# Decoder layer with latent attention, spatial gating and routed experts

A Trainium2 kernel in raw Bass, and a series of changes to it. Each change is traced through the code, then its result is given.

The kernel runs a sequence of blocks, each with one program per engine: input projection, attention operands, attention, output and router, experts, and a final combination. In the input projection the tensor engine transposes each of the eight 128-token tiles of x through PSUM banks 6 and 7; the scalar engine copies bank 6 and the vector engine copies bank 7 into m.xT. The tensor engine then multiplies m.xT by the scaled m.w_in into banks 0 to 2 or 3 to 5 by turns, and the normalised latents of each tile are transposed back through bank 6, from where latentT_copy takes them. Semaphores placed by hand order the engines against each other, and the class Chain makes an engine wait for the completion of each of its own steps. DMA queues load weights, gains and biases and raise a semaphore by 16 per transfer.

## The inputs

The reference program's inputs, by name, type and shape:

~~~text
x: float32 [1, 1024, 1024]
p: float32 [1, 1, 1024, 256]
positions: int32 [1, 1024]
attn_pre_g: float32 [1, 1024]
w_in: float32 [1, 1024, 1440]
q_norm_g: float32 [1, 256]
w_uq: float32 [1, 256, 8, 96]
kv_norm_g: float32 [1, 128]
w_ukv: float32 [1, 128, 8, 128]
sg_norm_g: float32 [1, 8, 64]
w_spatial: float32 [1, 8, 128, 128]
b_spatial: float32 [1, 8, 128]
mla_out_g: float32 [1, 512]
sg_out_g: float32 [1, 512]
w_out: float32 [1, 1024, 1024]
attn_post_g: float32 [1, 1024]
ffn_pre_g: float32 [1, 1024]
w_router: float32 [1, 1024, 32]
b_router: float32 [1, 32]
w_gate_up: float32 [1, 32, 1024, 2048]
b_gate_up: float32 [1, 32, 2048]
w_down: float32 [1, 32, 1024, 1024]
b_down: float32 [1, 32, 1024]
ffn_post_g: float32 [1, 1024]
w_ple_gate: float32 [1, 1024, 1024]
b_ple_gate: float32 [1, 1024]
w_ple_proj: float32 [1, 256, 1024]
ple_norm_g: float32 [1, 1024]
~~~

## The kernel

This version passes the check below. Parts that the changes do not touch are left out, as marked.

~~~python
from contextlib import ExitStack
import numpy as np
import concourse.bass as bass
from concourse import mybir
ALU = mybir.AluOpType
ACT = mybir.ActivationFunctionType
AX = mybir.AxisListType
F32 = mybir.dt.float32
F32R = mybir.dt.float32r
I32 = mybir.dt.int32
U32 = mybir.dt.uint32
P = 128
D = 1024
SEQ = 1024
T = SEQ // P
KD = D // P
H = 8
NOPE, ROPE, VH = 64, 32, 64
HR = ROPE // 2
QK = NOPE + ROPE
QL, KVL = 256, 128
QC = QL // P
A_COLS = QL + KVL + ROPE
SGW = 512
IN_COLS = A_COLS + 2 * SGW
HC = SGW // H
E = 32
TOPK = 4
F = 1024
KF = F // P
DP = 256
KP = DP // P
EPS = 1e-6
SCALE = float(QK) ** -0.5
LIMIT, ALPHA = 7.0, 1.702
TILE_ORDER = (0, 2, 4, 6, 7, 5, 3, 1)
THETA = 10000.0
NEG = -3.0e38
TWO_PI = 2 * np.pi
PI_A = 6.28125
PI_B = float(TWO_PI - PI_A)
ROUND = 1.5 * 2.0 ** 23
R_MAX = 3.1415925
CT = 320
CH = -(-CT // P)
REGION = -(-SEQ // CT) * CT
MORE = TOPK * SEQ // (CT + 1)
MAX_ITEMS = E + MORE
TAB = MAX_ITEMS + 1
WIDTHS = (128, 136, 144, 160, 176, 200, 256, 320)
EMPTY = 1 << 20
N_UNITS = 12
GU_UNITS = 8
RAW = 6
Y_BANKS = (0, 1, 4)
class Chain:
    def __init__(self, m, eng, own):
        self.eng, self.own, self.count = eng, own, m.count
    def __call__(self, ins, signal=None):
        s = self.own if signal is None else signal
        self.count[s.name] = self.count.get(s.name, 0) + 1
        ins.then_inc(s, 1)
        self.eng.wait_ge(s, self.count[s.name])
class Buffers:
    def __init__(self, nc, ctx):
        def sb(name, shape, dt=F32):
            return ctx.enter_context(nc.sbuf_tensor(name, shape, dt))
        self.sem = lambda name: ctx.enter_context(nc.semaphore(name))
# ... lines 69 to 74 left out
        self.h_rows = nc.dram_tensor("h_rows", [SEQ, D], F32).ap()
        self.choice_list = nc.dram_tensor("choice_list", [E * REGION, 2], I32).ap()
        self.y_choices = nc.dram_tensor("y_choices", [SEQ * TOPK, D], F32).ap()
        self.ps = ctx.enter_context(nc.psum_tensor("ps", [P, 8, 512], F32))
# ... lines 79 to 103 left out
        self.items = sb("items", [1, 3 * TAB + 1], I32)
        self.bias_cols = sb("bias_cols", [P, 2 * KF + KD, E])
        self.bias_now = sb("bias_now", [P, 2 * KF + KD])
        self.idx_next = sb("idx_next", [P, CH, 2], I32)
        self.idx_now = sb("idx_now", [P, CH, 2], I32)
        self.mix_s = self.stat[:, 128:128 + 2 * T]
        self.g_x, self.g_q, self.g_kv = self.gains[:, 0:8], self.gains[:, 8:10], self.gains[:, 10:11]
        self.g_mix = self.gains[:, 11:19]
    def open_early(self, nc, ctx):
        ring = ctx.enter_context(nc.sbuf_tensor("ring", [P, 24576], F32))
        work = ctx.enter_context(nc.sbuf_tensor("work", [P, 16384], F32))
# ... lines 115 to 129 left out
        self.w_out = ring[:, 12288:20480].rearrange("p (k n) -> p k n", k=KD)
        self.o_sb = ring[:, 20480:24576].rearrange("p (t c) -> p t c", t=T)
        self.post_g = ring[:, 0:1024]
        self.ffn_g = ring[:, 1024:2048]
# ... lines 134 to 147 left out
    def bank(self, i, rows=P):
        return self.ps[0:rows, i, :]
def columns(vector, k):
    return vector.rearrange("l (k p) -> p (l k)", k=k)
def on_all(vector):
    return vector.rearrange("l n -> (l n)").partition_broadcast(P)
def rope(v, step, x1, x2, cos, sin, tmp, signal=None):
    step(v.tensor_tensor(tmp[0], x1, cos, ALU.mult))
    step(v.tensor_tensor(tmp[1], x2, sin, ALU.mult))
    step(v.tensor_tensor(tmp[2], x2, cos, ALU.mult))
    step(v.tensor_tensor(tmp[3], x1, sin, ALU.mult))
    step(v.tensor_tensor(x1, tmp[0], tmp[1], ALU.subtract))
    step(v.tensor_tensor(x2, tmp[2], tmp[3], ALU.add), signal)
def input_projection(nc, m, x, positions, attn_pre_g, w_in, q_norm_g, w_uq, kv_norm_g, w_ukv, sg_norm_g, b_spatial,
                     mla_out_g, sg_out_g, b_router, b_gate_up, b_down):
    with ExitStack() as ctx:
        sem = m.sem
        x_loaded = m.x_loaded
        biases_loaded = sem("biases_loaded")
        gain_loaded = sem("gain_loaded")
        small_loaded = sem("small_loaded")
        w_in_loaded = [sem(f"w_in_loaded{k}") for k in range(KD // 2)]
        w_mid_loaded = sem("w_mid_loaded")
        consts_ready = sem("consts_ready")
        w_in_act = sem("w_in_act")
        w_in_dve = sem("w_in_dve")
        biasT_psum = sem("biasT_psum")
        biasT_copied = sem("biasT_copied")
        xT_psum = sem("xT_psum")
        xT_act = sem("xT_act")
        xT_dve = sem("xT_dve")
        root_x = sem("root_x")
        rstd_x = sem("rstd_x")
        angles = sem("angles")
        sines = sem("sines")
# ... lines 183 to 191 left out
        latentT_psum = sem("latentT_psum")
        latentT_copied = sem("latentT_copied")
        block = ctx.enter_context(nc.Block())
        bgu_rows = m.work[0:E, 8192:8192 + 2 * F]
        bd_rows = m.work[0:E, 8192 + 2 * F:8192 + 2 * F + D]
        ms = m.stat[:, T:2 * T]
        lat = m.stat[:, 2 * T:4 * T].rearrange("p (t c) -> p t c", t=T)
        sgs = m.stat[:, 32:32 + T * H].rearrange("p (t h) -> p t h", t=T)
        v_squares = m.ring[:, 18688:18688 + SGW]
        eps = m.eps[:, :]
        n_bias = 2 * KF + KD
        @block.sync
        def _(sp):
            x_t = x.rearrange("b (t p) d -> p (b t) d", p=P)
            wi = w_in.rearrange("l (k p) n -> p (l k) n", p=P)
            for t in range(T):
                sp.dma_start(m.x_sb[:, t, :], x_t[:, t, :]).then_inc(x_loaded[t], 16)
                if t == 1:
                    sp.dma_start(bgu_rows, b_gate_up.rearrange("l e n -> (l e) n")).then_inc(biases_loaded, 16)
                    sp.dma_start(bd_rows, b_down.rearrange("l e n -> (l e) n")).then_inc(biases_loaded, 16)
                    for k in range(0, KD, 2):
                        sp.dma_start(m.w_in[:, k:k + 2, :], wi[:, k:k + 2, :]).then_inc(w_in_loaded[k // 2], 16)
            sp.dma_start(m.sg_g, on_all(sg_norm_g.rearrange("l h c -> l (h c)"))).then_inc(w_mid_loaded, 16)
            sp.dma_start(m.w_uq, w_uq.rearrange("l (k p) h c -> p (l k) (h c)", p=P)).then_inc(w_mid_loaded, 16)
            sp.dma_start(m.w_ukv, w_ukv.rearrange("l p h c -> (l p) h c")).then_inc(w_mid_loaded, 16)
        @block.gpsimd
        def _(pool):
            g = nc.gpsimd
            step = Chain(m, pool, m.pool_step)
            pool.dma_start(m.g_x, columns(attn_pre_g, KD)).then_inc(gain_loaded, 16)
            pool.dma_start(m.posi[:, :], positions.rearrange("b (t p) -> p (b t)", p=P)).then_inc(small_loaded, 16)
            pool.dma_start(m.g_q, columns(q_norm_g, QC)).then_inc(small_loaded, 16)
            pool.dma_start(m.g_kv, columns(kv_norm_g, 1)).then_inc(small_loaded, 16)
            pool.dma_start(m.g_mix[:, 0:4], columns(mla_out_g, 4)).then_inc(small_loaded, 16)
            pool.dma_start(m.g_mix[:, 4:8], columns(sg_out_g, 4)).then_inc(small_loaded, 16)
            pool.dma_start(m.b_sp[:, :], b_spatial.rearrange("l h t -> t (l h)")).then_inc(small_loaded, 16)
            pool.dma_start(m.b_r[:, :], on_all(b_router)).then_inc(small_loaded, 16)
            step(g.memset(m.eps[:, :], EPS))
            step(g.memset(m.ident[:, :], 0.0))
            step(g.affine_select(out=m.ident[:, :], in_=m.ident[:, :], compare_op=ALU.not_equal, fill=1.0, base=0,
                                 pattern=[[-1, P]], channel_multiplier=1), consts_ready)
            inv = (np.float32(1.0) / np.power(np.float32(THETA), np.arange(0, ROPE, 2, dtype=np.float32)
                                              / np.float32(ROPE))).astype(np.float32)
            for i in range(HR):
                step(g.memset(m.invf[:, i:i + 1], float(inv[i])), consts_ready)
            step(g.memset(m.causal[:, :], 0.0))
            step(g.affine_select(out=m.causal[:, :], in_=m.causal[:, :], compare_op=ALU.is_ge, fill=NEG, base=0,
                                 pattern=[[-1, P]], channel_multiplier=1))
            step(g.memset(m.ones[:, :], 1.0))
            step(g.affine_select(out=m.before[:, :], in_=m.ones[:, :], compare_op=ALU.is_gt, fill=0.0, base=0,
                                 pattern=[[1, P]], channel_multiplier=-1))
            step(g.iota(m.choice_ids[:, :, :, 0], pattern=[[P, T], [0, TOPK]], base=0, channel_multiplier=1))
            step(g.iota(m.choice_ids[:, :, :, 1], pattern=[[P * TOPK, T], [1, TOPK]], base=0,
                        channel_multiplier=TOPK))
            step(g.memset(m.idx_next[:, :, :], EMPTY))
            pool.wait_ge(small_loaded, 7 * 16)
            pool.wait_ge(w_mid_loaded, 3 * 16)
            for k in range(QC):
                step(g.tensor_scalar(m.w_uq[:, k, :], m.w_uq[:, k, :], m.g_q[:, k:k + 1], None, ALU.mult))
            step(g.tensor_scalar(m.w_ukv, m.w_ukv, m.g_kv, None, ALU.mult))
        @block.scalar
        def _(act):
            s = nc.scalar
            step = Chain(m, act, m.act_step)
            def prepare_x(t):
                act.wait_ge(x_loaded[t], 16)
                step(s.activation(m.junk[:, :], m.x_sb[:, t, :], ACT.Square, accum_out=ms[:, t:t + 1]))
                step(s.activation(ms[:, t:t + 1], ms[:, t:t + 1], ACT.Sqrt, scale=1.0 / D, bias=eps), root_x)
                act.wait_ge(xT_psum, t + 1)
                step(s.activation(m.xT[:, 0:4, t * P:(t + 1) * P], m.bank(6).rearrange(
                    "p (k s) -> p k s", k=4), ACT.Copy), xT_act)
            act.wait_ge(consts_ready, 1)
            prepare_x(0)
            act.wait_ge(gain_loaded, 16)
            for k in range(1, KD, 2):
                act.wait_ge(w_in_loaded[k // 2], 16)
                step(s.activation(m.w_in[:, k, :], m.w_in[:, k, :], ACT.Copy, scale=m.g_x[:, k:k + 1]), w_in_act)
            act.wait_ge(angles, 1)
            step(s.activation(m.sinb[:, :, :], m.rtmp[0][:, :, :], ACT.Sin))
            step(s.activation(m.cosb[:, :, :], m.rtmp[0][:, :, :], ACT.Sin, scale=0.5), sines)
            act.wait_ge(biasT_psum, 2)
            for t in range(T):
                if t + 1 < T:
                    prepare_x(t + 1)
                act.wait_ge(rstd_x, t + 1)
                act.wait_ge(z_psum, t + 1)
                b = 3 * (t % 2)
                step(s.activation(m.v_sg[:, t, :], m.bank(b + 2), ACT.Gelu_apprx_tanh, scale=ms[:, t:t + 1]), z_gated)
                step(s.activation(m.u_sg[:, t, :], m.bank(b + 1), ACT.Gelu_apprx_tanh, scale=ms[:, t:t + 1]), z_gated)
                if t >= 1:
                    act.wait_ge(v_squared, t)
# ... lines 283 to 289 left out
        def _(dve):
            v = nc.vector
            step = Chain(m, dve, m.dve_step)
            def prepare_x(t):
                dve.wait_ge(root_x, t + 1)
                step(v.reciprocal(ms[:, t:t + 1], ms[:, t:t + 1]), rstd_x)
                dve.wait_ge(xT_psum, t + 1)
                step(v.tensor_copy(m.xT[:, 4:8, t * P:(t + 1) * P], m.bank(7).rearrange(
                    "p (k s) -> p k s", k=4)), xT_dve)
            prepare_x(0)
            for i in range(2):
                dve.wait_ge(biasT_psum, i + 1)
                n = min(16, n_bias - 16 * i)
                step(v.tensor_copy(m.bias_cols[:, 16 * i:16 * i + n, :], m.bank(6 + i)[:, 0:n * E].rearrange(
                    "p (c e) -> p c e", e=E)), biasT_copied)
            dve.wait_ge(gain_loaded, 16)
            for k in range(0, KD, 2):
                dve.wait_ge(w_in_loaded[k // 2], 16)
                step(v.tensor_scalar(m.w_in[:, k, :], m.w_in[:, k, :], m.g_x[:, k:k + 1], None, ALU.mult), w_in_dve)
            dve.wait_ge(small_loaded, 7 * 16)
            dve.wait_ge(consts_ready, 1 + HR)
            step(v.tensor_copy(m.posf[:, :], m.posi[:, :]))
            r0, r1 = m.rtmp[0][:, :, :], m.rtmp[1][:, :, :]
            wide = [P, T, HR]
            step(v.tensor_tensor(r0, m.posf[:, :].unsqueeze(2).broadcast_to(wide),
                                 m.invf[:, :].unsqueeze(1).broadcast_to(wide), ALU.mult))
            step(v.tensor_scalar(r1, r0, float(1.0 / TWO_PI), ROUND, ALU.mult, ALU.add))
            step(v.tensor_scalar(r1, r1, ROUND, None, ALU.subtract))
            step(v.scalar_tensor_tensor(r0, r1, -PI_A, r0, ALU.mult, ALU.add))
            step(v.scalar_tensor_tensor(r0, r1, -PI_B, r0, ALU.mult, ALU.add))
            step(v.tensor_scalar(r0, r0, R_MAX, -R_MAX, ALU.min, ALU.max), angles)
            dve.wait_ge(sines, 1)
            step(v.tensor_tensor(m.cosb[:, :, :], m.cosb[:, :, :], m.cosb[:, :, :], ALU.mult))
            step(v.tensor_scalar(m.cosb[:, :, :], m.cosb[:, :, :], -2.0, 1.0, ALU.mult, ALU.add))
            dve.wait_ge(w_mid_loaded, 3 * 16)
            def latentT_copy(t):
                dve.wait_ge(latentT_psum, t + 1)
                tok = slice(t * P, (t + 1) * P)
                b = m.bank(6)
                step(v.tensor_copy(m.cqT[:, :, tok], b[:, 0:QL].rearrange("p (k s) -> p k s", k=QC)))
                step(v.tensor_copy(m.ckvT[:, tok], b[:, QL:QL + P]))
                step(v.tensor_copy(m.krT[NOPE:QK, tok], b[NOPE:QK, QL + P:QL + 2 * P]), latentT_copied)
            for t in range(T):
                if t + 1 < T:
                    prepare_x(t + 1)
                dve.wait_ge(z_psum, t + 1)
                step(v.tensor_scalar(m.za[:, t, :], m.bank(3 * (t % 2))[:, 0:A_COLS], ms[:, t:t + 1], None, ALU.mult),
                     z_latent)
                for a, b, c in ((0, QL, 0), (QL, QL + KVL, 1)):
                    step(v.tensor_tensor_reduce(out=m.small_row[:, 0:b - a], in0=m.za[:, t, a:b], in1=m.za[:, t, a:b],
                                                scale=1.0, scalar=0.0, op0=ALU.mult, op1=ALU.add,
                                                accum_out=lat[:, t, c:c + 1]), latent_squares if c else None)
                rope(v, step, m.za[:, t, QL + KVL:QL + KVL + HR], m.za[:, t, QL + KVL + HR:A_COLS], m.cosb[:, t, :],
                     m.sinb[:, t, :], [r[:, t, :] for r in m.rtmp])
# ... lines 344 to 346 left out
                dve.wait_ge(root_latent, t + 1)
                step(v.reciprocal(lat[:, t, :], lat[:, t, :]))
                step(v.tensor_scalar(m.za[:, t, 0:QL], m.za[:, t, 0:QL], lat[:, t, 0:1], None, ALU.mult))
                step(v.tensor_scalar(m.za[:, t, QL:QL + KVL], m.za[:, t, QL:QL + KVL], lat[:, t, 1:2], None,
                                     ALU.mult), latent_ready)
                dve.wait_ge(v_root, t + 1)
                step(v.reciprocal(sgs[:, t, :], sgs[:, t, :]))
                grouped = m.v_sg[:, t, :].rearrange("p (h c) -> p h c", h=H)
                step(v.tensor_tensor(grouped, grouped, sgs[:, t, :].unsqueeze(2).broadcast_to([P, H, HC]), ALU.mult))
                step(v.tensor_tensor(m.v_sg[:, t, :], m.v_sg[:, t, :], m.sg_g, ALU.mult))
                if t >= 1:
                    latentT_copy(t - 1)
            latentT_copy(T - 1)
        @block.tensor
        def _(pe):
            mm, tr = nc.tensor.matmul, nc.tensor.transpose
            pe.wait_ge(consts_ready, 1)
            def transpose_biases(i):
                pe.wait_ge(biases_loaded, 32)
                for c in range(16 * i, min(16 * i + 16, n_bias)):
                    last = tr(m.bank(6 + i)[:, (c - 16 * i) * E:(c - 16 * i + 1) * E],
                              m.work[0:E, 8192 + c * P:8192 + (c + 1) * P], m.ident[0:E, 0:E])
                last.then_inc(biasT_psum, 1)
            def transpose_x(t):
                pe.wait_ge(x_loaded[t], 16)
                if t == 1:
                    pe.wait_ge(biasT_copied, 2)
                if t >= 3:
                    pe.wait_ge(latentT_copied, t - 2)
                for k in range(KD):
                    last = tr(m.bank(6 + k // 4)[:, (k % 4) * P:(k % 4 + 1) * P],
                              m.x_sb[:, t, k * P:(k + 1) * P], m.ident[:, :])
                last.then_inc(xT_psum, 1)
            transpose_x(0)
            pe.wait_ge(xT_act, 1)
            pe.wait_ge(xT_dve, 1)
            for i in range(2):
                transpose_biases(i)
            def transpose_latents(t):
                pe.wait_ge(latent_ready, t + 1)
                pe.wait_ge(xT_act, min(t + 3, T))
                if t >= 1:
                    pe.wait_ge(latentT_copied, t)
                b = m.bank(6)
                for i in range(3):
                    tr(b[:, i * P:(i + 1) * P], m.za[:, t, i * P:(i + 1) * P], m.ident[:, :])
                tr(b[0:QK, 3 * P:4 * P], m.za[:, t, A_COLS - QK:A_COLS], m.ident[:, :]).then_inc(latentT_psum, 1)
            for t in range(T):
                if t >= 2:
                    pe.wait_ge(z_latent, t - 1)
                    pe.wait_ge(z_gated, 2 * (t - 1))
                pe.wait_ge(xT_act, t + 1)
                pe.wait_ge(xT_dve, t + 1)
                for k in range(KD):
                    if t == 0:
                        pe.wait_ge(w_in_act if k % 2 else w_in_dve, k // 2 + 1)
                    if k == KD // 2 and t + 1 < T:
                        transpose_x(t + 1)
                    if t >= 1 and k == KD - 1:
                        transpose_latents(t - 1)
                    for j, (a, b) in enumerate(((0, A_COLS), (A_COLS, A_COLS + SGW), (A_COLS + SGW, IN_COLS))):
                        last = mm(m.bank(3 * (t % 2) + j)[:, 0:b - a], m.xT[:, k, t * P:(t + 1) * P],
                                  m.w_in[:, k, a:b], start=(k == 0), stop=(k == KD - 1))
                last.then_inc(z_psum, 1)
            transpose_latents(T - 1)
def attention_operands(nc, m, w_spatial):
    with ExitStack() as ctx:
        sem = m.sem
        w_sp_loaded = sem("w_sp_loaded")
        w_spT_psum = sem("w_spT_psum")
        w_spT_copied = sem("w_spT_copied")
# ... lines 418 to 434 left out
        def _(sp):
            sp.dma_start(m.w_sp, w_spatial.rearrange("l h t s -> t (l h) s")).then_inc(w_sp_loaded, 16)
        @block.gpsimd
        def _(pool):
            g = nc.gpsimd
            step = Chain(m, pool, m.pool_step)
            for h in range(H):
                step(g.tensor_copy(m.kT[NOPE:QK, h, :], m.krT[NOPE:QK, :]))
            for i in range(2):
                pool.wait_ge(w_spT_copied, i + 1)
                part = m.w_spT[:, 4 * i:4 * i + 4, :]
                step(g.affine_select(out=part, in_=part, compare_op=ALU.is_ge, fill=0.0, base=0,
                                     pattern=[[0, 4], [1, P]], channel_multiplier=-1), w_spT_masked)
        @block.scalar
        def _(act):
            s = nc.scalar
            step = Chain(m, act, m.act_step)
            for i in range(2):
                act.wait_ge(w_spT_psum, i + 1)
                step(s.activation(m.w_spT[:, 4 * i:4 * i + 4, :], m.bank(6 + i).rearrange("p (h s) -> p h s", h=4),
                                  ACT.Copy), w_spT_copied)
            for t in range(T + 1):
                if t < T:
                    act.wait_ge(q_psum, t + 1)
                    if t >= 2:
                        act.wait_ge(qT_psum, t - 1)
                    for i in range(2):
                        step(s.activation(q_row[:, t % 2, half * i:half * i + half, :],
                                          m.bank(2 * (t % 2) + i)[:, 0:half * QK].rearrange(
                                              "p (h c) -> p h c", h=half), ACT.Copy), q_copied)
                if t >= 1:
                    act.wait_ge(qT_psum, t)
                    step(s.activation(m.qT[:, 0:half, (t - 1) * P:t * P], m.bank(4, QK).rearrange(
                        "p (h s) -> p h s", h=half), ACT.Copy), qT_act)
            for n, (kind, i, j) in enumerate(kv_jobs):
                if n % 2 == 0:
                    act.wait_ge(kv_psum, n + 1)
                    if kind == "k":
                        step(s.activation(m.kT[0:NOPE, i, j * 512:(j + 1) * 512], m.bank(6, NOPE), ACT.Copy), kv_act)
                    else:
                        step(s.activation(m.v_sb[:, i, :], m.bank(6), ACT.Copy), kv_act)
        @block.vector
        def _(dve):
            v = nc.vector
            step = Chain(m, dve, m.dve_step)
            for t in range(T + 1):
                if t < T:
                    dve.wait_ge(q_copied, 2 * (t + 1))
                    q = q_row[:, t % 2, :, :]
                    turn = [P, H, HR]
                    rope(v, step, q[:, :, NOPE:NOPE + HR], q[:, :, NOPE + HR:QK],
                         m.cosb[:, t, :].unsqueeze(1).broadcast_to(turn),
                         m.sinb[:, t, :].unsqueeze(1).broadcast_to(turn), [r[:, :, :] for r in m.rtmp], q_roped)
                if t >= 1:
                    dve.wait_ge(qT_psum, t)
                    step(v.tensor_copy(m.qT[:, half:H, (t - 1) * P:t * P], m.bank(5, QK).rearrange(
                        "p (h s) -> p h s", h=half)), qT_dve)
            for n, (kind, i, j) in enumerate(kv_jobs):
                if n % 2 == 1:
                    dve.wait_ge(kv_psum, n + 1)
                    if kind == "k":
                        step(v.tensor_copy(m.kT[0:NOPE, i, j * 512:(j + 1) * 512], m.bank(7, NOPE)), kv_dve)
                    else:
                        step(v.tensor_copy(m.v_sb[:, i, :], m.bank(7)), kv_dve)
            for h in range(H):
                dve.wait_ge(sg_psum, h + 1)
                u = m.u_sg[:, :, h * HC:(h + 1) * HC]
                step(v.scalar_tensor_tensor(u, m.bank(h % 4).rearrange("p (t c) -> p t c", t=T), m.b_sp[:, h:h + 1],
                                            u, ALU.add, ALU.mult), sg_gated)
        @block.tensor
        def _(pe):
            mm, tr = nc.tensor.matmul, nc.tensor.transpose
            pe.wait_ge(w_sp_loaded, 16)
            for i in range(2):
                for h in range(4):
                    last = tr(m.bank(6 + i)[:, h * P:(h + 1) * P], m.w_sp[:, 4 * i + h, :], m.ident[:, :])
                last.then_inc(w_spT_psum, 1)
            for t in range(T + 1):
# ... lines 513 to 521 left out
                if t >= 1:
# ... lines 523 to 526 left out
                    for h in range(H):
                        last = tr(m.bank(4 + h // half, QK)[:, (h % half) * P:(h % half + 1) * P],
                                  q_row[:, (t - 1) % 2, h, :], m.ident[:, :])
                    last.then_inc(qT_psum, 1)
            pe.wait_ge(w_spT_copied, 2)
            for n, (kind, i, j) in enumerate(kv_jobs):
                if n >= 2:
                    pe.wait_ge(kv_act if n % 2 == 0 else kv_dve, n // 2)
                if kind == "k":
                    last = mm(m.bank(6 + n % 2, NOPE), m.w_ukv[:, i, 0:NOPE], m.ckvT[:, j * 512:(j + 1) * 512],
                              start=True, stop=True)
                else:
                    last = mm(m.bank(6 + n % 2), m.ckvT[:, i * P:(i + 1) * P], m.w_ukv[:, :, NOPE:NOPE + VH],
                              start=True, stop=True)
# ... lines 541 to 547 left out
def attention(nc, m, w_out, w_out_loaded, w_out_scaled):
    with ExitStack() as ctx:
        sem = m.sem
        empty_ready = sem("empty_ready")
        cleared = sem("cleared")
        scores_psum = sem("scores_psum")
        max_ready = sem("max_ready")
        probs_ready = sem("probs_ready")
        pT_psum = sem("pT_psum")
        pT_act = sem("pT_act")
        pT_dve = sem("pT_dve")
        o_psum = sem("o_psum")
        o_ready = sem("o_ready")
        block = ctx.enter_context(nc.Block())
        jobs = [(h, i) for h in range(H) for i in TILE_ORDER]
        N = len(jobs)
        empty = m.junk[:, 0:E * REGION * 2 // P].bitcast(I32)
        squares = m.scr[:, 2560:3072]
        nmax, rsum, rinv = m.stat[:, 96:100], m.stat[:, 100:104], m.stat[:, 104:108]
        def wide(n):
            return sum(i >= 4 for _, i in jobs[:n])
        @block.sync
        def _(sp):
            wo = w_out.rearrange("l (k p) n -> p (l k) n", p=P)
            for k in range(0, KD, 4):
                sp.dma_start(m.w_out[:, k:k + 4, :], wo[:, k:k + 4, :]).then_inc(w_out_loaded, 16)
            sp.wait_ge(empty_ready, 1)
            sp.dma_start(m.choice_list.rearrange("(p c) o -> p (c o)", p=P), empty).then_inc(cleared, 16)
            sp.wait_ge(cleared, 16)
        @block.gpsimd
        def _(pool):
            g = nc.gpsimd
            step = Chain(m, pool, m.pool_step)
            step(g.memset(empty, EMPTY), empty_ready)
            pool.wait_ge(w_out_loaded, 32)
            for k in range(KD):
                step(g.tensor_scalar(m.w_out[:, k, :], m.w_out[:, k, :], m.g_mix[:, k:k + 1], None, ALU.mult),
                     w_out_scaled)
        @block.scalar
        def _(act):
            s = nc.scalar
            step = Chain(m, act, m.act_step)
            def mix_square(row, c):
                step(s.activation(squares, row, ACT.Square, accum_out=m.mix_s[:, c:c + 1]), m.mix_squares)
            for n in range(N + 1):
                if n < N:
                    w = (jobs[n][1] + 1) * P
                    act.wait_ge(max_ready, n + 1)
                    if n >= 2:
                        act.wait_ge(pT_psum, n - 1)
                    if n >= 4:
                        act.wait_ge(o_ready, n - 3)
                    step(s.activation(m.probs[:, n % 2, 0:w], m.ps[:, 2 * (n % 2):2 * (n % 2) + 2, :].rearrange(
                        "p b c -> p (b c)")[:, 0:w], ACT.Exp, bias=nmax[:, n % 4:n % 4 + 1], scale=SCALE,
                        accum_out=rsum[:, n % 4:n % 4 + 1]), probs_ready)
                if n >= 1:
                    l = n - 1
                    w = min(4, jobs[l][1] + 1) * P
                    act.wait_ge(pT_psum, l + 1)
                    if l >= 2:
                        act.wait_ge(o_psum, l - 1)
                    step(s.activation(m.probsT[:, l % 2, 0:w], m.bank(4)[:, 0:w], ACT.Copy), pT_act)
                if n % T == T // 2:
                    mix_square(m.u_sg[:, n // T, :], T + n // T)
                if n - 2 >= N - T:
                    act.wait_ge(o_ready, n - 1)
                    mix_square(m.o_sb[:, jobs[n - 2][1], :], jobs[n - 2][1])
            act.wait_ge(o_ready, N)
            mix_square(m.o_sb[:, jobs[N - 1][1], :], jobs[N - 1][1])
        @block.vector
        def _(dve):
            v = nc.vector
            step = Chain(m, dve, m.dve_step)
            for n in range(N + 2):
                if n < N:
                    i = jobs[n][1]
                    w = (i + 1) * P
                    s = m.ps[:, 2 * (n % 2):2 * (n % 2) + 2, :].rearrange("p b c -> p (b c)")
                    dve.wait_ge(scores_psum, n + 1)
                    if n >= 4:
                        dve.wait_ge(probs_ready, n - 3)
# ... lines 629 to 632 left out
                l = n - 1
                if 0 <= l < N and jobs[l][1] >= 4:
                    w = (jobs[l][1] - 3) * P
                    dve.wait_ge(pT_psum, l + 1)
                    if l >= 2:
# ... lines 638 to 640 left out
                if l >= 0:
                    h, i = jobs[l]
                    dve.wait_ge(probs_ready, l + 1)
                    step(v.reciprocal(rinv[:, l % 4:l % 4 + 1], rsum[:, l % 4:l % 4 + 1]))
                    dve.wait_ge(o_psum, l + 1)
                    step(v.tensor_scalar(m.o_sb[:, i, h * VH:(h + 1) * VH], m.bank(6 + l % 2)[:, 0:VH],
                                         rinv[:, l % 4:l % 4 + 1], None, ALU.mult), o_ready)
        @block.tensor
        def _(pe):
            mm, tr = nc.tensor.matmul, nc.tensor.transpose
            for n in range(-1, N + 1):
                if n + 1 < N:
                    l = n + 1
                    h, i = jobs[l]
                    if l >= 2:
                        pe.wait_ge(probs_ready, l - 1)
                    for b in range(i // 4 + 1):
                        w = min(512, (i + 1) * P - 512 * b)
                        last = mm(m.bank(2 * (l % 2) + b)[:, 0:w], m.qT[:, h, i * P:(i + 1) * P],
                                  m.kT[:, h, 512 * b:512 * b + w], start=True, stop=True)
                    last.then_inc(scores_psum, 1)
                if 0 <= n < N:
                    i = jobs[n][1]
                    pe.wait_ge(probs_ready, n + 1)
                    if n >= 1:
# ... lines 666 to 668 left out
                    for j in range(i + 1):
                        last = tr(m.bank(4 + j // 4)[:, (j % 4) * P:(j % 4 + 1) * P],
                                  m.probs[:, n % 2, j * P:(j + 1) * P], m.ident[:, :])
                    last.then_inc(pT_psum, 1)
                if n >= 1:
                    l = n - 1
                    h, i = jobs[l]
                    pe.wait_ge(pT_act, l + 1)
                    if wide(l + 1):
# ... lines 678 to 684 left out
def output_and_router(nc, m, x, w_out_scaled, attn_post_g, ffn_pre_g, w_router):
    with ExitStack() as ctx:
# ... lines 687 to 741 left out
        def _(sp):
            sp.dma_start(m.post_g, on_all(attn_post_g)).then_inc(gains_loaded, 16)
            sp.dma_start(m.ffn_g, on_all(ffn_pre_g)).then_inc(gains_loaded, 16)
            sp.dma_start(m.w_router, w_router.rearrange("l (k p) e -> p (l k) e", p=P)).then_inc(gains_loaded, 16)
            x_t = x.rearrange("b (t p) d -> p (b t) d", p=P)
            for t in range(T):
                sp.dma_start(m.x_sb[:, t, :], x_t[:, t, :]).then_inc(m.x_loaded[t], 16)
            h_t = m.h_rows.rearrange("(t p) d -> p t d", p=P)
            for t in range(T):
                sp.wait_ge(h_ready, t + 1)
                sp.dma_start(h_t[:, t, :], m.h_row[:, t % 2, :]).then_inc(h_stored[t % 2], 16)
            for b in range(2):
                sp.wait_ge(h_stored[b], 16 * (T // 2))
        @block.gpsimd
        def _(pool):
            g = nc.gpsimd
            step = Chain(m, pool, m.pool_step)
            exact = dict(allow_small_or_imprecise_dtypes=True)
            step(g.iota(expert_no, pattern=[[1, E]], base=0, channel_multiplier=0, **exact))
            step(g.iota(first_slot, pattern=[[REGION, E]], base=0, channel_multiplier=0, **exact))
            step(g.iota(number, pattern=[[1, MORE + 1]], base=0, channel_multiplier=0, **exact), iotas_ready)
            for t in range(T):
                pool.wait_ge(slots_ready, t + 1)
                for k in range(TOPK):
                    pool.indirect_dma_start(m.choice_list, bass.IndirectOffsetOnAxis(m.slots[:, t, k:k + 1], 0),
                                            m.choice_ids[:, t, k, :], None).then_inc(list_written, 16)
        @block.scalar
        def _(act):
            s = nc.scalar
            step = Chain(m, act, m.act_step)
            step(s.activation(mix_s, mix_s, ACT.Sqrt, scale=1.0 / SGW, bias=eps), mix_root)
            def mixT_half(t):
                act.wait_ge(mixT_psum, t + 1)
                step(s.activation(m.mixT[:, 0:4, t * P:(t + 1) * P], m.bank(0).rearrange("p (k s) -> p k s", k=4),
                                  ACT.Copy), mixT_act)
            mixT_half(0)
            mixT_half(1)
            for t in range(T):
                act.wait_ge(y_psum, t + 1)
                b = 2 + 2 * (t % 2)
                step(s.activation(m.junk[:, :], m.ps[:, b:b + 2, :].rearrange("p b c -> p (b c)"), ACT.Square,
                                  accum_out=ys[:, 0:1]))
                step(s.activation(ys[:, 1:2], ys[:, 0:1], ACT.Sqrt, scale=1.0 / D, bias=eps), y_root)
                act.wait_ge(x1_ready, t + 1)
                step(s.activation(m.junk[:, :], m.x_sb[:, t, :], ACT.Square, accum_out=xs[:, 0:1]))
                step(s.activation(xs[:, 1:2], xs[:, 0:1], ACT.Sqrt, scale=1.0 / D, bias=eps), x1_root)
                if t + 2 < T:
                    mixT_half(t + 2)
                act.wait_ge(hT_psum, t + 1)
                if t >= 1:
                    act.wait_ge(logits_psum, t)
                step(s.activation(m.hT[:, 0:4, :], m.bank(6).rearrange("p (k s) -> p k s", k=4), ACT.Copy), hT_act)
            act.wait_ge(tops_ready, 1)
            step(s.activation(shifted, shifted, ACT.Exp), exps_ready)
        @block.vector
        def _(dve):
            v = nc.vector
            step = Chain(m, dve, m.dve_step)
            dve.wait_ge(mix_root, 1)
            step(v.reciprocal(mix_s, mix_s))
            def mix_norm(t):
                step(v.tensor_scalar(m.o_sb[:, t, :], m.o_sb[:, t, :], mix_s[:, t:t + 1], None, ALU.mult))
                step(v.tensor_scalar(m.u_sg[:, t, :], m.u_sg[:, t, :], mix_s[:, T + t:T + t + 1], None, ALU.mult),
                     mix_normed)
# ... lines 806 to 816 left out
            for t in range(T):
                b = 2 + 2 * (t % 2)
                dve.wait_ge(y_root, t + 1)
                step(v.reciprocal(ys[:, 2:3], ys[:, 1:2]))
                y = m.y_row[:, 0, :]
                step(v.scalar_tensor_tensor(y, m.ps[:, b:b + 2, :].rearrange("p b c -> p (b c)"), ys[:, 2:3],
# ... lines 823 to 825 left out
                dve.wait_ge(x1_root, t + 1)
                step(v.reciprocal(xs[:, 2:3], xs[:, 1:2]))
                if t >= 2:
                    dve.wait_ge(h_stored[t % 2], 16 * (t // 2))
# ... lines 830 to 854 left out
            step(v.tensor_reduce(out=gate_sum, in_=shifted, op=ALU.add, axis=AX.X))
            step(v.reciprocal(gate_sum, gate_sum))
            step(v.tensor_tensor(m.gates[:, :, :], shifted, gate_sum.unsqueeze(2).broadcast_to([P, T, TOPK]),
                                 ALU.mult))
# ... lines 859 to 968 left out
def experts(nc, m, late, w_gate_up, w_down, p, w_ple_gate, w_ple_proj):
    with ExitStack() as ctx:
        sem = m.sem
        def sb(name, shape, dt=F32):
            return ctx.enter_context(nc.sbuf_tensor(name, shape, dt))
# ... lines 974 to 1007 left out
        def unit_used(eng, i, u):
            if u >= GU_UNITS:
                eng.wait_ge(down_psum, i * KD + 2 * (u - GU_UNITS) + 3)
            else:
                eng.wait_ge(gate_psum if u % 2 == 0 else up_psum, i * KF + u - u % 2 + 2)
        @block.sync
        def _(sp):
# ... lines 1015 to 1121 left out
        def _(dve):
# ... lines 1123 to 1133 left out
            with dve.Fori(0, MAX_ITEMS) as i:
                cls = class_of(dve, i)
                with dve.If(cls > 0):
                    for n in by_width(dve, cls):
# ... lines 1138 to 1142 left out
                        for pair in range(half):
                            for c in range(2):
                                f = 2 * pair + c
                                dve.wait_ge(gate_psum, i * KF + f + 1)
                                v.tensor_scalar(gate[:, c, 0:n], m.bank(2 + c)[:, 0:n], m.bias_now[:, f:f + 1],
                                                LIMIT, ALU.add, ALU.min).then_inc(gate_read, 1)
                            for c in range(2):
                                f = 2 * pair + c
                                dve.wait_ge(up_psum, i * KF + f + 1)
                                v.tensor_scalar(up[:, c, 0:n], m.bank(4 + c)[:, 0:n],
                                                m.bias_now[:, KF + f:KF + f + 1], LIMIT, ALU.add,
                                                ALU.min).then_inc(up_read, 1)
                            dve.wait_ge(up_read, i * KF + 2 * pair + 4)
                            v.tensor_scalar(up[:, :, 0:n], up[:, :, 0:n], -LIMIT, 1.0, ALU.max,
# ... lines 1157 to 1242 left out
class LateWeights:
    def __init__(self, nc, ctx, m):
        both = ctx.enter_context(nc.sbuf_tensor("late_weights", [P, KD * D + KP * D + T * DP], F32))
# ... lines 1246 to 1249 left out
def combine_and_embed(nc, m, late, ffn_post_g, b_ple_gate, ple_norm_g, out):
    with ExitStack() as ctx:
        sem = m.sem
        def sb(name, shape):
            return ctx.enter_context(nc.sbuf_tensor(name, shape, F32))
# ... lines 1255 to 1288 left out
        def _(sp):
            out_t = out.rearrange("b (t p) d -> p (b t) d", p=P)
            y_t = m.y_choices.rearrange("(t p k) d -> p t (k d)", p=P, k=TOPK)
            for t in range(T):
                if t >= 2:
                    sp.wait_ge(y_ready, t - 1)
                sp.dma_start(choices[:, t % 2, :, :].rearrange("p k d -> p (k d)"), y_t[:, t, :]
                             ).then_inc(choices_loaded[t % 2], 16)
                if t == 0:
                    sp.dma_start(post_g[:, :], on_all(ffn_post_g)).then_inc(gains_loaded, 16)
                    sp.dma_start(gate_b[:, :], on_all(b_ple_gate)).then_inc(gains_loaded, 16)
                    sp.dma_start(norm_g[:, :], on_all(ple_norm_g)).then_inc(gains_loaded, 16)
            for t in range(T):
                sp.wait_ge(out_ready, t + 1)
                sp.dma_start(out_t[:, t, :], m.x_sb[:, t, :]).then_inc(out_stored, 16)
            sp.wait_ge(out_stored, 16 * T)
        @block.gpsimd
        def _(pool):
            g = nc.gpsimd
            step = Chain(m, pool, m.pool_step)
            for t in range(T):
                pool.wait_ge(embedding_ready, t + 1)
                step(g.tensor_tensor(m.x_sb[:, t, :], m.x_sb[:, t, :], prod[:, t, :], ALU.add), out_ready)
# ... lines 1312 to 1396 left out
        def _(pe):
# ... lines 1398 to 1403 left out
            def transpose_x(t):
                pe.wait_ge(x2_ready, t + 1)
                if t >= 1:
                    pe.wait_ge(inT_act, t)
                    pe.wait_ge(inT_dve, t)
                for k in range(KD):
                    last = tr(m.bank(4 + k // 4)[:, (k % 4) * P:(k % 4 + 1) * P], m.x_sb[:, t, k * P:(k + 1) * P],
                              m.ident[:, :])
                last.then_inc(inT_psum, 1)
# ... lines 1413 to 1428 left out
            for t in range(T):
# ... lines 1430 to 1441 left out
                last.then_inc(gate_psum, 1)
def decoder_layer(nc, x, p, positions, attn_pre_g, w_in, q_norm_g, w_uq, kv_norm_g, w_ukv, sg_norm_g, w_spatial,
                  b_spatial, mla_out_g, sg_out_g, w_out, attn_post_g, ffn_pre_g, w_router, b_router, w_gate_up,
                  b_gate_up, w_down, b_down, ffn_post_g, w_ple_gate, b_ple_gate, w_ple_proj, ple_norm_g, out):
# ... lines 1446 to 1459 left out
_INS = ["x", "p", "positions", "attn_pre_g", "w_in", "q_norm_g", "w_uq", "kv_norm_g", "w_ukv", "sg_norm_g",
# ... lines 1461 to 1463 left out
def kernel(**inputs):
# ... lines 1465 to 1468 left out
    for name in _INS:
        a = np.ascontiguousarray(inputs[name])
        arrays[f"in_{name}"] = a
        args.append(nc.dram_tensor(f"in_{name}", a.shape, mybir.dt.from_np(a.dtype), kind="ExternalInput").ap())
    out = nc.dram_tensor("out", (1, SEQ, D), F32, kind="ExternalOutput").ap()
# ... lines 1474 to 1477 left out
~~~

## The check

Each version is built for the chip and then run in the instruction-level simulator with its race detector on. The run must end, and the outputs must be finite and agree with the reference within bounds. A version can fail by a data race (a PSUM bank conflict among them), a semaphore race, a deadlock, NaN or inf, wrong values, a read of memory that it has not written, or a refusal by the build. The simulator fills memory that was never written with NaN and refuses most reads of bytes that still belong to an earlier tile.

## Change 1, to the kernel above

~~~diff
--- before.py
+++ after.py
@@ -164,7 +164,6 @@
         sem = m.sem
         x_loaded = m.x_loaded
         biases_loaded = sem("biases_loaded")
-        gain_loaded = sem("gain_loaded")
         small_loaded = sem("small_loaded")
         w_in_loaded = [sem(f"w_in_loaded{k}") for k in range(KD // 2)]
         w_mid_loaded = sem("w_mid_loaded")
@@ -218,7 +217,7 @@
         def _(pool):
             g = nc.gpsimd
             step = Chain(m, pool, m.pool_step)
-            pool.dma_start(m.g_x, columns(attn_pre_g, KD)).then_inc(gain_loaded, 16)
+            pool.dma_start(m.g_x, columns(attn_pre_g, KD)).then_inc(small_loaded, 16)
             pool.dma_start(m.posi[:, :], positions.rearrange("b (t p) -> p (b t)", p=P)).then_inc(small_loaded, 16)
             pool.dma_start(m.g_q, columns(q_norm_g, QC)).then_inc(small_loaded, 16)
             pool.dma_start(m.g_kv, columns(kv_norm_g, 1)).then_inc(small_loaded, 16)
@@ -244,7 +243,7 @@
             step(g.iota(m.choice_ids[:, :, :, 1], pattern=[[P * TOPK, T], [1, TOPK]], base=0,
                         channel_multiplier=TOPK))
             step(g.memset(m.idx_next[:, :, :], EMPTY))
-            pool.wait_ge(small_loaded, 7 * 16)
+            pool.wait_ge(small_loaded, 8 * 16)
             pool.wait_ge(w_mid_loaded, 3 * 16)
             for k in range(QC):
                 step(g.tensor_scalar(m.w_uq[:, k, :], m.w_uq[:, k, :], m.g_q[:, k:k + 1], None, ALU.mult))
@@ -262,7 +261,7 @@
                     "p (k s) -> p k s", k=4), ACT.Copy), xT_act)
             act.wait_ge(consts_ready, 1)
             prepare_x(0)
-            act.wait_ge(gain_loaded, 16)
+            act.wait_ge(small_loaded, 8 * 16)
             for k in range(1, KD, 2):
                 act.wait_ge(w_in_loaded[k // 2], 16)
                 step(s.activation(m.w_in[:, k, :], m.w_in[:, k, :], ACT.Copy, scale=m.g_x[:, k:k + 1]), w_in_act)
@@ -302,11 +301,10 @@
                 n = min(16, n_bias - 16 * i)
                 step(v.tensor_copy(m.bias_cols[:, 16 * i:16 * i + n, :], m.bank(6 + i)[:, 0:n * E].rearrange(
                     "p (c e) -> p c e", e=E)), biasT_copied)
-            dve.wait_ge(gain_loaded, 16)
+            dve.wait_ge(small_loaded, 8 * 16)
             for k in range(0, KD, 2):
                 dve.wait_ge(w_in_loaded[k // 2], 16)
                 step(v.tensor_scalar(m.w_in[:, k, :], m.w_in[:, k, :], m.g_x[:, k:k + 1], None, ALU.mult), w_in_dve)
-            dve.wait_ge(small_loaded, 7 * 16)
             dve.wait_ge(consts_ready, 1 + HR)
             step(v.tensor_copy(m.posf[:, :], m.posi[:, :]))
             r0, r1 = m.rtmp[0][:, :, :], m.rtmp[1][:, :, :]
~~~

The change drops the semaphore gain_loaded, has the load of m.g_x signal small_loaded instead, and makes the gpsimd, scalar and vector programs wait for eight transfers on it, the vector program doing so earlier than before. Two things are to be checked: whether m.g_x has fully landed before either engine scales m.w_in, and whether the vector program's moved wait still covers its read of m.posi.

Eight transfers now raise small_loaded: m.g_x, m.posi, m.g_q, m.g_kv, the two halves of m.g_mix, m.b_sp and m.b_r. Each adds 16, so the total is 128, and all three programs wait for `8 * 16`. The Trainium skill's page "DMA: Bandwidth & Descriptors" states that an intermediate count does not tell which bytes have landed. Here the wait is for the whole sum, so m.g_x has landed with the other seven. The scalar engine passes this wait before it scales the odd k of m.w_in, and the vector engine passes it before the even k.

The m.posi transfer is one of the same eight. The vector engine's wait stands before its loop over k, and `step(v.tensor_copy(m.posf[:, :], m.posi[:, :]))` follows in the same program, so the read still comes after a count of 128. The eight transfers open the gpsimd program with no wait ahead of them, so moving the wait earlier cannot close a circle.

Verdict: it passes the check.

Result: the version passed the check.

## Change 2, on top of change 1

~~~diff
--- before.py
+++ after.py
@@ -383,8 +383,6 @@
             def transpose_latents(t):
                 pe.wait_ge(latent_ready, t + 1)
                 pe.wait_ge(xT_act, min(t + 3, T))
-                if t >= 1:
-                    pe.wait_ge(latentT_copied, t)
                 b = m.bank(6)
                 for i in range(3):
                     tr(b[:, i * P:(i + 1) * P], m.za[:, t, i * P:(i + 1) * P], m.ident[:, :])
~~~

The change removes from transpose_latents the tensor engine's wait on latentT_copied, leaving its waits on latent_ready and xT_act. Two things are to be checked: whether the wait on latentT_copied in transpose_x orders latentT_copy(t - 1) before transpose_latents(t) wherever a later x tile remains, and whether bank 6 has been read by latentT_copy before it is rewritten for the last two tiles.

transpose_latents(t) is called in the tensor engine's iteration t + 1 at `k == KD - 1`, after transpose_x(t + 2) at `k == KD // 2`. With t + 2 as its argument, `pe.wait_ge(latentT_copied, t - 2)` waits for t copies, which are latentT_copy(0) to latentT_copy(t - 1). T is 8, so the order holds for t = 1 to 5.

For t = 6 the call stands in iteration 7, where `t + 1 < T` is false and no transpose_x runs. The last one, transpose_x(7), waited for five copies, 0 to 4. The remaining waits are latent_ready at 7 and xT_act at 8. The vector engine gives the seventh latent_ready in its iteration 6 and calls latentT_copy(5) only at the end of that iteration. The tensor engine may therefore write bank 6 while latentT_copy(5) reads it, which the Trainium skill's page "PSUM — Partial Sum Buffer" names a collision. transpose_latents(7) stands the same way to latentT_copy(6).

Verdict: it fails with a data race.

Result: the version failed with a data race.

~~~text
PsumBankConflict: PSUM bank conflict (core 0): PE WRITE(ps) and the earlier DVE READ(ps) both use PSUM bank 6, partitions 0-31, and nothing orders them: the earlier instruction is DVE instruction #174 and engine PE is only synchronized with DVE instructions through #169. Two engines may not access one 2048-byte PSUM bank within the same 32-partition quadrant at the same time, reads included and whether or not their bytes overlap (here partitions 0-127 on DVE and 0-127 on PE): the bank is one single-ported RAM per partition and the hardware does not arbitrate. On trn2 the NEFF runs to completion and NRT reports TRAINIUM_NC_ERROR_TYPE_PSUM_COLLISION (NRT_EXEC_COMPLETED_WITH_ERR, code 1004), a colliding read can return corrupted data and a colliding Activation or DVE write is mostly dropped; measured for every pairing of a PE write, an Activation read or write and a DVE read or write in one block, clean across quadrants and across banks. Order the two with a semaphore wait, or put them on different banks. (neuron-cc's scheduler fences such pairs, in a pass concourse does not run; Tile serializes the accesses to each PSUM bank.)
[cut]
~~~

## Change 3, on top of change 1

~~~diff
--- before.py
+++ after.py
@@ -382,9 +382,7 @@
                 transpose_biases(i)
             def transpose_latents(t):
                 pe.wait_ge(latent_ready, t + 1)
-                pe.wait_ge(xT_act, min(t + 3, T))
-                if t >= 1:
-                    pe.wait_ge(latentT_copied, t)
+                pe.wait_ge(xT_act, min(t + 2, T))
                 b = m.bank(6)
                 for i in range(3):
                     tr(b[:, i * P:(i + 1) * P], m.za[:, t, i * P:(i + 1) * P], m.ident[:, :])
~~~

The change makes transpose_latents wait for one fewer xT_act signal, min(t + 2, T), and removes its wait on latentT_copied. Two things are to be checked: whether the scalar engine has copied the tile that transpose_x(t + 2) left in bank 6 before transpose_latents(t) overwrites it, and whether latentT_copy(t - 1) has finished reading bank 6 by then.

transpose_x(t + 2) writes banks 6 and 7 at `k == KD // 2` of the tensor engine's iteration t + 1, and transpose_latents(t) writes bank 6 at `k == KD - 1` of the same iteration. The scalar engine's copy of x tile t + 2 out of `m.bank(6)` is its xT_act increment number t + 3. The new wait asks for t + 2, a count which that iteration already required at its top. For t = 0 the count 2 is reached by tiles 0 and 1, and latent_ready at 1 concerns tile 0's latents in m.za. The latents of tile 0 can thus be written into bank 6 before or while the scalar engine copies x tile 2 from it: the two accesses collide, and the copy can take latents for x.

latentT_copy(t - 1) is still covered for t = 1 to 5, since transpose_x(t + 2) waits for latentT_copied at t. For t = 6 and 7 no such call is made, so bank 6 is unguarded there as well. That second fault lies later; the first is met at t = 0.

Verdict: it fails with a data race.

Result: the version failed with a data race.

~~~text
PsumBankConflict: PSUM bank conflict (core 0): Activation READ(ps) and the earlier PE WRITE(ps) both use PSUM bank 6, partitions 0-31, and nothing orders them: the earlier instruction is PE instruction #94 and engine Activation is only synchronized with PE instructions through #84. Two engines may not access one 2048-byte PSUM bank within the same 32-partition quadrant at the same time, reads included and whether or not their bytes overlap (here partitions 0-127 on PE and 0-127 on Activation): the bank is one single-ported RAM per partition and the hardware does not arbitrate. On trn2 the NEFF runs to completion and NRT reports TRAINIUM_NC_ERROR_TYPE_PSUM_COLLISION (NRT_EXEC_COMPLETED_WITH_ERR, code 1004), a colliding read can return corrupted data and a colliding Activation or DVE write is mostly dropped; measured for every pairing of a PE write, an Activation read or write and a DVE read or write in one block, clean across quadrants and across banks. Order the two with a semaphore wait, or put them on different banks. (neuron-cc's scheduler fences such pairs, in a pass concourse does not run; Tile serializes the accesses to each PSUM bank.)
[cut]
~~~
